# A change to a kernel

A Trainium2 kernel in Tile. Each change is traced through the code before it is run; then its result is given, and at the end why.

## The reference

~~~python
import numpy as np
def setup_inputs():
    batch, dim_i, dim_j, dim_k = 32, 256, 256, 128
    return {
        "x": np.random.randn(batch, dim_i).astype(np.float32),
        "y": np.random.randn(batch, dim_j).astype(np.float32),
        "weight": np.random.randn(dim_k, dim_i, dim_j).astype(np.float32),
    }
def reference(x: np.ndarray, y: np.ndarray, weight: np.ndarray) -> np.ndarray:
    return np.einsum('bi,bj,kij->bk', x, y, weight).astype(np.float32)
import numpy as _np_drawn
_drawn = setup_inputs
def setup_inputs():
    _np_drawn.random.seed(89404950)
    return _drawn()
~~~

## The kernel

This version passes the check below.

~~~python
from contextlib import ExitStack
import concourse.bass as bass
import concourse.tile as tile
from concourse import bass_utils, mybir
from concourse._compat import with_exitstack
UNITS = (
    tuple(range(0, 32, 4)),
    tuple(range(1, 32, 4)),
    (2, 10, 18, 26, 6, 22),
    (3, 11, 19, 27),
    (14, 30, 7),
    (15, 31),
    (23,),
)
LOADS = (
    (16,), (8, 24), (4, 12, 20, 28), tuple(range(1, 32, 4)), (2, 10, 18, 26),
    (6, 22), (3, 11, 19, 27), (14, 30), (7,), (15, 31),
)
LAST = ((0, 4), (4, 6), (6, 7), (7, 8))
BANKS = 8
@with_exitstack
def kernel_body(
    ctx: ExitStack,
    tc: tile.TileContext,
    x: bass.AP,
    y: bass.AP,
    weight: bass.AP,
    out: bass.AP,
):
    nc = tc.nc
    P = 128
    f32 = mybir.dt.float32
    bf16 = mybir.dt.bfloat16
    mult = mybir.AluOpType.mult
    add = mybir.AluOpType.add
    AX = mybir.AxisListType.X
    B, I = x.shape
    _, J = y.shape
    K, _, _ = weight.shape
    KK = P // B
    IP = P // KK
    IC = I // IP
    G = K // KK
    Q = P // 32
    assert KK * B == P and IP * KK == P and IC * IP == I and G * KK == K
    places = [g for unit in UNITS for g in unit]
    place_of = {g: i for i, g in enumerate(places)}
    assert sorted(places) == list(range(G)) and len(UNITS[-1]) == 1 and B == 32
    def sbuf(name, shape, dtype):
        return nc.alloc_sbuf_tensor(name, shape, dtype).ap()
    def rows_of(groups):
        step = G // len(groups)
        assert all(g == groups[0] + n * step for n, g in enumerate(groups))
        v = weight.rearrange("(u s) (ip ic) j -> s ip u (ic j)", s=step, ic=IC)
        return v[groups[0]]
    def w_of(groups):
        at = [place_of[g] for g in groups]
        step = at[1] - at[0] if len(at) > 1 else 1
        assert all(a == at[0] + n * step for n, a in enumerate(at))
        return w_sb[:, at[0]:at[-1] + 1:step, :]
    w_sb = sbuf("w_sb", [P, G, IC * J], bf16)
    w0 = sbuf("w0", [P, IC * J], f32)
    x_sb = sbuf("x_sb", [B, I], f32)
    y_sb = sbuf("y_sb", [B, J], f32)
    ident = sbuf("ident", [P, P], f32)
    mask = sbuf("mask", [P, KK], f32)
    yt = sbuf("yt", [B, J // 32, B], f32)
    y_rep = sbuf("y_rep", [B, J // 32, B, KK], f32)
    x_rep = sbuf("x_rep", [B, IC, IP, KK], f32)
    xt = sbuf("xt", [P, IC, B], f32)
    xblk = sbuf("xblk", [P, IC, B, KK], bf16)
    y4 = sbuf("y4", [P, J], f32)
    tmp = sbuf("tmp", [P, 2, max(map(len, UNITS)), J], f32)
    acc = sbuf("acc", [P, G], f32)
    ps = nc.alloc_psum_tensor("ps", [P, BANKS, 2, J], f32).ap()
    s_w = [nc.alloc_semaphore(f"w{load[0]}") for load in LOADS]
    sem_of = {g: s for s, load in zip(s_w, LOADS) for g in load}
    s_last = [nc.alloc_semaphore(f"wl{lo}") for lo, _ in LAST]
    s_w0 = nc.alloc_semaphore("w0f")
    s_x = nc.alloc_semaphore("x")
    s_y = nc.alloc_semaphore("y")
    s_pool = nc.alloc_semaphore("pool")
    s_act = nc.alloc_semaphore("act")
    s_pe = nc.alloc_semaphore("pe")
    s_dve = nc.alloc_semaphore("dve")
    s_fin = nc.alloc_semaphore("fin")
    s_out = nc.alloc_semaphore("out")
    sems = [*s_w, *s_last, s_w0, s_x, s_y, s_pool, s_act, s_pe, s_dve, s_fin]
    nums = [s.num for s in sems]
    assert nums == list(range(nums[0], nums[0] + len(nums)))
    for ins in (
        nc.sync.dma_start(out=w0, in_=rows_of((0,))).then_inc(s_w0, 16),
        nc.scalar.dma_start(out=x_sb, in_=x).then_inc(s_x, 16),
        nc.scalar.dma_start(out=y_sb, in_=y).then_inc(s_y, 16),
    ):
        tc.no_tile_sem_insts.add(ins.ins.name)
    tc.close()
    tc.compile()
    pool, act, v, pe, sp = nc.gpsimd, nc.scalar, nc.vector, nc.tensor, nc.sync
    for n, (load, s) in enumerate(zip(LOADS, s_w)):
        pool.dma_start(out=w_of(load), in_=rows_of(load)).then_inc(s, 16)
        if n == 1:
            pool.memset(ident, 0.0).then_inc(s_pool, 1)
            pool.affine_select(
                out=ident, in_=ident, compare_op=mybir.AluOpType.not_equal, fill=1.0,
                base=0, pattern=[[-1, P]], channel_multiplier=1,
            )._wait_ge(s_pool, 1).then_inc(s_pool, 1)
    for s, (lo, hi) in zip(s_last, LAST):
        pool.dma_start(
            out=w_sb[:, G - 1, lo * J:hi * J],
            in_=rows_of(UNITS[-1])[:, :, lo * J:hi * J],
        ).then_inc(s, 16)
    for h in range(2):
        lo, hi = h * IC * J // 2, (h + 1) * IC * J // 2
        c = act.copy(out=w_sb[:, place_of[0], lo:hi], in_=w0[:, lo:hi])
        if h == 0:
            c._wait_ge(s_w0, 16)
        c.then_inc(s_act, 1)
    n_dve = 0
    def done(ins):
        nonlocal n_dve
        n_dve += 1
        ins.then_inc(s_dve, 1)
        return n_dve
    t = done(v.tensor_copy(
        out=x_rep,
        in_=x_sb.rearrange("b (ip ic) -> b ic ip", ic=IC).unsqueeze(3)
        .to_broadcast([B, IC, IP, KK]),
    )._wait_ge(s_x, 16))
    for q in range(Q):
        c = v.transpose(
            out=xt[q * 32:(q + 1) * 32, :, :],
            in_=x_rep[:, :, q * IP // Q:(q + 1) * IP // Q, :],
        )
        if q == 0:
            c._wait_ge(s_dve, t)
        done(c)
    t = done(v.tensor_reduce(
        out=mask, in_=ident.rearrange("p (ip kk) -> p kk ip", kk=KK), axis=AX, op=add,
    )._wait_ge(s_pool, 2))
    for kk in range(KK):
        c = v.tensor_scalar(
            out=xblk[:, :, :, kk], in0=xt, scalar1=mask[:, kk:kk + 1],
            scalar2=None, op0=mult,
        )
        if kk == 0:
            c._wait_ge(s_dve, t)
        t_x = done(c)
    t = done(v.transpose(
        out=yt, in_=y_sb.rearrange("b (jb j) -> b jb j", j=32),
    )._wait_ge(s_y, 16))
    t = done(v.tensor_copy(
        out=y_rep, in_=yt.unsqueeze(3).to_broadcast([B, J // 32, B, KK]),
    )._wait_ge(s_dve, t))
    BQ = B // Q
    for q in range(Q):
        c = v.transpose(
            out=y4[q * 32:(q + 1) * 32, :].rearrange("p (jb j) -> p jb j", j=32),
            in_=y_rep[:, :, q * BQ:(q + 1) * BQ, :],
        )
        if q == 0:
            c._wait_ge(s_dve, t)
        t = done(c)
    v.wait_ge(s_dve, t)
    def product(out, lhsT, rhs, first, last, load):
        return pe.add_instruction(mybir.InstMatmult(
            name=nc.get_next_instruction_name(), engine=mybir.EngineType.PE,
            ins=[pe.lower_ap(rhs), pe.lower_ap(lhsT)], outs=[pe.lower_ap(out)],
            start_tensor_calc=first, stop_tensor_calc=last,
            tile_size=(P, P), tile_position=(0, 0), ldweights=load,
        ))
    pe.wait_ge(s_act, 2)
    pe.wait_ge(s_dve, t_x)
    at_dve = t_x
    n_pe = 0
    freed = [0] * BANKS
    landed = set()
    p0 = bank = 0
    held = None
    for u, unit in enumerate(UNITS):
        n_g = len(unit)
        n_b = (n_g + 1) // 2
        if bank + n_b > BANKS:
            bank = 0
        free = max(freed[bank:bank + n_b])
        if free > at_dve:
            pe.wait_ge(s_dve, free)
            at_dve = free
        up = (len(UNITS) - 1 - u) % 2 == 0
        order = range(IC) if up else range(IC - 1, -1, -1)
        for n_ic, ic in enumerate(order):
            for h in range(n_b):
                n = min(2, n_g - 2 * h)
                at = p0 + 2 * h
                need = [sem_of[g] for g in places[at:at + n] if g in sem_of]
                need = [s for n_s, s in enumerate(need)
                        if s.num not in landed and s not in need[:n_s]]
                if u == len(UNITS) - 1:
                    need = [s for s, (lo, _) in zip(s_last, LAST) if lo == ic]
                landed |= {s.num for s in need}
                for s in need[:-1]:
                    pe.wait_ge(s, 16)
                c = product(
                    ps[:, bank + h, :n, :],
                    xblk[:, ic, :, :].rearrange("p b kk -> p (b kk)"),
                    w_sb[:, at:at + n, ic * J:(ic + 1) * J],
                    first=(n_ic == 0), last=(n_ic == IC - 1), load=(held != ic),
                )
                held = ic
                if need:
                    c._wait_ge(need[-1], 16)
                if n_ic == IC - 1 and h == n_b - 1:
                    c.then_inc(s_pe, 1)
        n_pe += 1
        prod = tmp[:, u % 2, :n_g, :]
        sums = ps[:, bank:bank + n_b, :, :].rearrange("p a h j -> p (a h) j")[:, :n_g, :]
        if n_g > 1:
            t = done(v.tensor_tensor(
                out=prod, in0=sums, in1=y4.unsqueeze(1).to_broadcast([P, n_g, J]), op=mult,
            )._wait_ge(s_pe, n_pe))
            freed[bank:bank + n_b] = [t] * n_b
            lo = 0
            while lo < n_g:
                hi = lo + 1
                while hi < n_g and unit[hi] - unit[hi - 1] == unit[lo + 1] - unit[lo]:
                    hi += 1
                step = unit[lo + 1] - unit[lo] if hi - lo > 1 else 1
                c = v.tensor_reduce(
                    out=acc[:, unit[lo]:unit[hi - 1] + 1:step], in_=prod[:, lo:hi, :],
                    axis=AX, op=add,
                )
                if lo == 0:
                    c._wait_ge(s_dve, t)
                done(c)
                lo = hi
        else:
            done(v.tensor_tensor_reduce(
                out=prod[:, 0, :], in0=sums[:, 0, :], in1=y4, scale=1.0, scalar=0.0,
                op0=mult, op1=add, accum_out=acc[:, unit[0]:unit[0] + 1],
            )._wait_ge(s_pe, n_pe))
        bank += n_b
        p0 += n_g
    out_v = out.rearrange("b (kk g) -> b kk g", kk=KK)
    sp.dma_start(out=out_v, in_=acc)._wait_ge(s_dve, n_dve).then_inc(s_out, 16)
    sp.sem_inc(s_fin, 1)
    pool.wait_ge(s_fin, 1)
    pool.dma_reset(range(nums[0], nums[-1] + 1))
    pool.sem_clear(range(nums[0], nums[-1] + 1))
    sp.wait_ge(s_out, 16)
    sp.sem_clear(s_out)
_INS = ['x', 'y', 'weight']
_OUTS = [((32, 128), 'float32')]
def kernel(**inputs):
    import numpy as _np
    import concourse.bacc as _bacc
    import concourse.tile as _tile
    from concourse import mybir as _mybir
    from concourse.bass_utils import run_bass_kernel_spmd as _run
    nc = _bacc.Bacc("TRN2", target_bir_lowering=False, num_devices=1)
    arrays, args = {}, []
    for name in _INS:
        a = _np.ascontiguousarray(inputs[name])
        if a.dtype.kind in "iu":
            a = a.astype(_np.int64)
        arrays[f"in_{name}_dram"] = a
        args.append(nc.dram_tensor(f"in_{name}_dram", a.shape, _mybir.dt.from_np(a.dtype), kind="ExternalInput").ap())
    for i, (shape, dtype) in enumerate(_OUTS):
        dt = _mybir.dt.from_np(_np.dtype(dtype))
        args.append(nc.dram_tensor(f"out_{i}_dram", shape, dt, kind="ExternalOutput").ap())
    with _tile.TileContext(nc) as tc:
        kernel_body(tc, *args)
    r = _run(nc, [arrays], core_ids=[0])
    got = tuple(r.results[0][f"out_{i}_dram"] for i in range(len(_OUTS)))
    return got[0]
~~~

## The check

Each version is built for the chip and then run in the instruction-level simulator with its race detector on. The run must end, and the outputs must be finite and agree with the reference within bounds. A version can fail by a data race, a semaphore race, a deadlock, NaN or inf, wrong values, a read of memory that it has not written, or a refusal by the build. The simulator fills memory that was never written with NaN and refuses most reads of bytes that still belong to an earlier tile. Tile gives a tile its slot at its first write; tiles of one tag take their slots in the order in which the code first writes them, while other ready work may be reordered; a deadlock over slots is found when the kernel is built.

## Change 1, to the kernel above

~~~diff
--- before.py
+++ after.py
@@ -4,19 +4,28 @@
 from concourse import bass_utils, mybir
 from concourse._compat import with_exitstack
 UNITS = (
-    tuple(range(0, 32, 4)),
+    tuple(range(0, 32, 2)),
     tuple(range(1, 32, 4)),
-    (2, 10, 18, 26, 6, 22),
     (3, 11, 19, 27),
-    (14, 30, 7),
+    (7, 23),
     (15, 31),
-    (23,),
 )
 LOADS = (
-    (16,), (8, 24), (4, 12, 20, 28), tuple(range(1, 32, 4)), (2, 10, 18, 26),
-    (6, 22), (3, 11, 19, 27), (14, 30), (7,), (15, 31),
+    ((16,), 0, 8),
+    ((8, 24), 0, 8),
+    ((4, 12, 20, 28), 0, 8),
+    (tuple(range(2, 32, 4)), 0, 8),
+    (tuple(range(1, 32, 4)), 0, 8),
+    ((3, 11, 19, 27), 0, 8),
+    ((7, 23), 0, 4),
+    ((7, 23), 4, 8),
+    ((15, 31), 0, 3),
+    ((15, 31), 3, 5),
+    ((15, 31), 5, 6),
+    ((15,), 6, 8),
+    ((31,), 6, 7),
+    ((31,), 7, 8),
 )
-LAST = ((0, 4), (4, 6), (6, 7), (7, 8))
 BANKS = 8
 @with_exitstack
 def kernel_body(
@@ -45,7 +54,7 @@
     assert KK * B == P and IP * KK == P and IC * IP == I and G * KK == K
     places = [g for unit in UNITS for g in unit]
     place_of = {g: i for i, g in enumerate(places)}
-    assert sorted(places) == list(range(G)) and len(UNITS[-1]) == 1 and B == 32
+    assert sorted(places) == list(range(G)) and len(UNITS[-1]) == 2 and B == 32
     def sbuf(name, shape, dtype):
         return nc.alloc_sbuf_tensor(name, shape, dtype).ap()
     def rows_of(groups):
@@ -73,9 +82,11 @@
     tmp = sbuf("tmp", [P, 2, max(map(len, UNITS)), J], f32)
     acc = sbuf("acc", [P, G], f32)
     ps = nc.alloc_psum_tensor("ps", [P, BANKS, 2, J], f32).ap()
-    s_w = [nc.alloc_semaphore(f"w{load[0]}") for load in LOADS]
-    sem_of = {g: s for s, load in zip(s_w, LOADS) for g in load}
-    s_last = [nc.alloc_semaphore(f"wl{lo}") for lo, _ in LAST]
+    s_w = [nc.alloc_semaphore(f"w{n}") for n in range(len(LOADS))]
+    sem_of = {
+        (g, ic): s
+        for s, (groups, lo, hi) in zip(s_w, LOADS) for g in groups for ic in range(lo, hi)
+    }
     s_w0 = nc.alloc_semaphore("w0f")
     s_x = nc.alloc_semaphore("x")
     s_y = nc.alloc_semaphore("y")
@@ -85,7 +96,7 @@
     s_dve = nc.alloc_semaphore("dve")
     s_fin = nc.alloc_semaphore("fin")
     s_out = nc.alloc_semaphore("out")
-    sems = [*s_w, *s_last, s_w0, s_x, s_y, s_pool, s_act, s_pe, s_dve, s_fin]
+    sems = [*s_w, s_w0, s_x, s_y, s_pool, s_act, s_pe, s_dve, s_fin]
     nums = [s.num for s in sems]
     assert nums == list(range(nums[0], nums[0] + len(nums)))
     for ins in (
@@ -97,19 +108,17 @@
     tc.close()
     tc.compile()
     pool, act, v, pe, sp = nc.gpsimd, nc.scalar, nc.vector, nc.tensor, nc.sync
-    for n, (load, s) in enumerate(zip(LOADS, s_w)):
-        pool.dma_start(out=w_of(load), in_=rows_of(load)).then_inc(s, 16)
+    for n, ((groups, lo, hi), s) in enumerate(zip(LOADS, s_w)):
+        pool.dma_start(
+            out=w_of(groups)[:, :, lo * J:hi * J],
+            in_=rows_of(groups)[:, :, lo * J:hi * J],
+        ).then_inc(s, 16)
         if n == 1:
             pool.memset(ident, 0.0).then_inc(s_pool, 1)
             pool.affine_select(
                 out=ident, in_=ident, compare_op=mybir.AluOpType.not_equal, fill=1.0,
                 base=0, pattern=[[-1, P]], channel_multiplier=1,
             )._wait_ge(s_pool, 1).then_inc(s_pool, 1)
-    for s, (lo, hi) in zip(s_last, LAST):
-        pool.dma_start(
-            out=w_sb[:, G - 1, lo * J:hi * J],
-            in_=rows_of(UNITS[-1])[:, :, lo * J:hi * J],
-        ).then_inc(s, 16)
     for h in range(2):
         lo, hi = h * IC * J // 2, (h + 1) * IC * J // 2
         c = act.copy(out=w_sb[:, place_of[0], lo:hi], in_=w0[:, lo:hi])
@@ -179,7 +188,8 @@
     held = None
     for u, unit in enumerate(UNITS):
         n_g = len(unit)
-        n_b = (n_g + 1) // 2
+        last = u == len(UNITS) - 1
+        n_b = n_g if last else n_g // 2
         if bank + n_b > BANKS:
             bank = 0
         free = max(freed[bank:bank + n_b])
@@ -188,56 +198,50 @@
             at_dve = free
         up = (len(UNITS) - 1 - u) % 2 == 0
         order = range(IC) if up else range(IC - 1, -1, -1)
-        for n_ic, ic in enumerate(order):
-            for h in range(n_b):
-                n = min(2, n_g - 2 * h)
-                at = p0 + 2 * h
-                need = [sem_of[g] for g in places[at:at + n] if g in sem_of]
-                need = [s for n_s, s in enumerate(need)
-                        if s.num not in landed and s not in need[:n_s]]
-                if u == len(UNITS) - 1:
-                    need = [s for s, (lo, _) in zip(s_last, LAST) if lo == ic]
-                landed |= {s.num for s in need}
-                for s in need[:-1]:
-                    pe.wait_ge(s, 16)
-                c = product(
-                    ps[:, bank + h, :n, :],
-                    xblk[:, ic, :, :].rearrange("p b kk -> p (b kk)"),
-                    w_sb[:, at:at + n, ic * J:(ic + 1) * J],
-                    first=(n_ic == 0), last=(n_ic == IC - 1), load=(held != ic),
-                )
-                held = ic
-                if need:
-                    c._wait_ge(need[-1], 16)
-                if n_ic == IC - 1 and h == n_b - 1:
-                    c.then_inc(s_pe, 1)
-        n_pe += 1
+        steps = [(ic, h, n_g // n_b * h) for ic in order for h in range(n_b)]
+        if last:
+            steps = steps[:12] + [(6, 0, 0), (7, 0, 0), (6, 1, 1), (7, 1, 1)]
+        for n_step, (ic, h, o) in enumerate(steps):
+            n = n_g // n_b
+            need = []
+            for g in unit[o:o + n]:
+                s = sem_of.get((g, ic))
+                if s is not None and s.num not in landed:
+                    landed.add(s.num)
+                    need.append(s)
+            for s in need[:-1]:
+                pe.wait_ge(s, 16)
+            c = product(
+                ps[:, bank + h, :n, :],
+                xblk[:, ic, :, :].rearrange("p b kk -> p (b kk)"),
+                w_sb[:, p0 + o:p0 + o + n, ic * J:(ic + 1) * J],
+                first=(ic == order[0]), last=(ic == order[-1]), load=(held != ic),
+            )
+            held = ic
+            if need:
+                c._wait_ge(need[-1], 16)
+            if n_step == len(steps) - 1 or (last and n_step == len(steps) - 3):
+                n_pe += 1
+                c.then_inc(s_pe, 1)
         prod = tmp[:, u % 2, :n_g, :]
-        sums = ps[:, bank:bank + n_b, :, :].rearrange("p a h j -> p (a h) j")[:, :n_g, :]
-        if n_g > 1:
+        if last:
+            sums = ps[:, bank:bank + n_g, 0, :]
+        else:
+            sums = ps[:, bank:bank + n_b, :, :].rearrange("p a h j -> p (a h) j")
+        if not last:
             t = done(v.tensor_tensor(
                 out=prod, in0=sums, in1=y4.unsqueeze(1).to_broadcast([P, n_g, J]), op=mult,
             )._wait_ge(s_pe, n_pe))
             freed[bank:bank + n_b] = [t] * n_b
-            lo = 0
-            while lo < n_g:
-                hi = lo + 1
-                while hi < n_g and unit[hi] - unit[hi - 1] == unit[lo + 1] - unit[lo]:
-                    hi += 1
-                step = unit[lo + 1] - unit[lo] if hi - lo > 1 else 1
-                c = v.tensor_reduce(
-                    out=acc[:, unit[lo]:unit[hi - 1] + 1:step], in_=prod[:, lo:hi, :],
-                    axis=AX, op=add,
-                )
-                if lo == 0:
-                    c._wait_ge(s_dve, t)
-                done(c)
-                lo = hi
+            done(v.tensor_reduce(
+                out=acc[:, unit[0]:unit[-1] + 1:unit[1] - unit[0]], in_=prod, axis=AX, op=add,
+            )._wait_ge(s_dve, t))
         else:
-            done(v.tensor_tensor_reduce(
-                out=prod[:, 0, :], in0=sums[:, 0, :], in1=y4, scale=1.0, scalar=0.0,
-                op0=mult, op1=add, accum_out=acc[:, unit[0]:unit[0] + 1],
-            )._wait_ge(s_pe, n_pe))
+            for n, g in enumerate(unit):
+                done(v.tensor_tensor_reduce(
+                    out=prod[:, n, :], in0=sums[:, n, :], in1=y4, scale=1.0, scalar=0.0,
+                    op0=mult, op1=add, accum_out=acc[:, g:g + 1],
+                )._wait_ge(s_pe, n_pe - 1 + n))
         bank += n_b
         p0 += n_g
     out_v = out.rearrange("b (kk g) -> b kk g", kk=KK)
~~~

### Trace

1. Hunks in order.
- `UNITS`: five units of 16, 8, 4, 2, 2 groups; touches `place_of`, banks, the size of `tmp`.
- `LOADS`: 14 entries with an `ic` range; `LAST` removed.
- The assert wants a last unit of 2.
- `s_w` has 14 semaphores; `sem_of` is keyed by `(g, ic)`; `s_last` leaves `sems`.
- Pool DMAs slice `w_of` and `rows_of` by columns; the `LAST` loop goes.
- `n_b` differs for the last unit; `steps` replaces the loop nest; `s_pe` gains an increment.
- `sums`, one `tensor_reduce` per unit, two `tensor_tensor_reduce` in the last unit.

2. Constants: B=32, KK=4, IP=32, IC=8, G=32, J=256. Places: even group g at g/2 (0..15); 1,5,…,29 at 16..23; 3,11,19,27 at 24..27; 7,23 at 28,29; 15,31 at 30,31. All 32 groups appear once.

3. Do the asserts in `rows_of` and `w_of` hold? `rows_of` needs step `G // len(groups)`.
- (8,24): step 16, places 4,12.
- (4,12,20,28): step 8, places 2,6,10,14.
- (2,6,…,30): step 4, places 1,3,…,15.
- (1,5,…,29): step 4, places 16..23.
- (3,11,19,27): step 8. (7,23) and (15,31): step 16. Singles: step 32.
The view is `[ip, u, (ic j)]` after `v[groups[0]]`, three dims, so `[:, :, lo * J:hi * J]` is valid on both sides. The casting f32→bf16 DMAs stay on the GpSimd queue, where the Trainium skill ("DMA: Bandwidth & Descriptors") requires a cast to be issued. Nothing trips.

4. Is every `(g, ic)` loaded? Group 0 comes from `act.copy` under `pe.wait_ge(s_act, 2)`. Even groups: 16; 8,24; 4,12,20,28; 2,6,…,30, which makes 15. Groups 7,23: ic 0–4 and 4–8. Group 15: 0–3, 3–5, 5–6, 6–8. Group 31: 0–3, 3–5, 5–6, 6–7, 7–8. The ranges are complete and disjoint, and each DMA has its own semaphore, raised by 16 once.

5. SBUF: `tmp` grows to 2×16×256×4 = 32768 B. `w_sb` 131072, `w0` 8192, `x_rep` 4096, `y_rep` 4096, `xblk` 2048, the rest under 8 KiB. The total is near 188 KiB against about 208 KiB usable, so it fits.

6. Banks and `freed`. Let D be `n_dve` after the prologue.
- u=0: `n_b`=8, banks 0–7, `free`=0. `tensor_tensor` is D+1, reduce D+2, `freed`=[D+1]×8, `bank`=8.
- u=1: `n_b`=4, 8+4>8, `bank`=0. `pe.wait_ge(s_dve, D+1)`. Banks 0–3, `freed[0:4]`=D+3, `bank`=4.
- u=2: `n_b`=2, banks 4–5, `free`=D+1, equal to `at_dve`, already waited. `freed[4:6]`=D+5.
- u=3: `n_b`=1, bank 6, `free`=D+1. `freed[6]`=D+7, `bank`=7.
- u=4: `n_b`=2, 7+2>8, banks 0–1, `free`=D+3, PE waits for it.
Can PE write a bank that DVE still reads? During u=2 DVE reads 0–3 while PE writes 4–5; during u=3 DVE may read 0–5 while PE writes 6; during u=4 DVE may read 4–6 while PE writes 0–1. Every reuse sits behind the wait on the last reader.

7. Load waits on PE. u=0 is `up` (4%2=0), ic=0 first: h=0 covers groups 0,2 and needs `s_w[3]`; h=1 (4,6) needs `s_w[2]`; h=2 (8,10) `s_w[1]`; h=4 (16,18) `s_w[0]`. u=1 runs down from ic=7 and waits on `s_w[4]`; u=2 on `s_w[5]`. u=3 runs down ((4−3)%2=1): ic=7 waits on `s_w[7]`, ic=3 on `s_w[6]`. u=4 is up: (0,0) `s_w[8]`, (3,0) `s_w[9]`, (5,0) `s_w[10]`, (6,0) `s_w[11]`, (6,1) `s_w[12]`, (7,1) `s_w[13]`. `landed` skips only semaphores that an earlier matmul waited on, and matmuls start in program order. All 14 are waited once; each is raised by a DMA with no wait of its own, and the one wait between them on the Pool queue, `affine_select`'s `_wait_ge(s_pool, 1)`, is met by Pool's own earlier memset, so no cycle forms.

8. Accumulation flags. `first=(ic == order[0])` is ic=0 for up units and ic=7 for down units. Each unit holds one group of matmuls per bank, output 2×256 = 512 fp32, one bank. In u=4, `n`=1, `o`=h; `steps[:12]` is ic 0..5 for h=0,1, then (6,0),(7,0),(6,1),(7,1). Bank 0 gets ic 0..7 of place 30, bank 1 of place 31. The Trainium skill ("PSUM — Partial Sum Buffer") says a first matmul clears bits only in its own bank, so the two open groups leave each other alone.

9. Are the stationary weights right under `load=(held != ic)`? At unit borders: u=0 ends on 7, u=1 starts on 7; u=1 ends on 0, u=2 starts on 0; u=2→u=3 on 7; u=3→u=4 on 0. The tail 6,7,6,7 changes ic each step, so each loads. `held` follows issue order exactly.

10. `s_pe` counts. u=0..3 raise it once each: 1..4, waited as `n_pe`. u=4 has 16 steps: `n_step`=13 is (7,0,0), the last write to bank 0, value 5; `n_step`=15 gives 6. The waits are `n_pe - 1 + n` = 5 and 6. Does the read of bank 0 at value 5 collide? PE then writes only bank 1. The Trainium skill ("TensorE: Matmul & The Clock Gate") states that matmuls start and end in program order, so value 5 covers all of bank 0. `sums = ps[:, 0:2, 0, :]` reads the half that `:n` wrote; the other half is not read.

11. `tensor_tensor` for u=0 reads all 8 banks, 4096 fp32 per partition, one PSUM input. The rearrange `(a h)` merges contiguous dims, `n_g`=16 matches `prod`, and place order equals unit order. The passing version spans 4 banks; the Trainium skill says trn2 reads several banks in one instruction. No printed line limits the count.

12. `acc` slices: `0:31:2` (16), `1:30:4` (8), `3:28:8` (4), `7:24:16` (2), then columns 15 and 31. All 32 columns are written once. Each reduce waits `s_dve` ≥ t for its product.

13. `tmp` slot reuse. u=2 writes slot 0, read by reduce D+2. Is that read finished? Reduce D+4 waits for D+3; the VectorE queue is strict FIFO and its `s_dve` count reaching D+3 includes D+2, and the u=2 product is issued after D+4. u=3 against D+4: reduce D+6 waits for D+5, same chain. u=4 writes slot 0 rows 0,1, read by D+6; D+8 waited for D+7. The two `tensor_tensor_reduce` write different rows and different `acc` columns. Closed by the waits on t.

14. Tail. The output DMA waits for `n_dve`=D+10, which follows `s_pe`=6 and so every PE wait. `s_w` is still allocated contiguously before `s_w0`, so the `nums` assert holds and the clear follows `s_fin`.

15. No fault found in loads, banks, counts or values; precision is unchanged. The riskiest new access is the read of bank 0 while PE still writes bank 1, closed by `n_step == len(steps) - 3` with `_wait_ge(s_pe, n_pe - 1 + n)`. The residual risk is a builder limit on the 8-bank read. The forecast is a pass.

Verdict before the run: it passes the check (chance of passing: 88 in 100).

### Result

The version passed the check.

## Why change 1 passed

A near version failed with a data race:

~~~text
PsumBankConflict: PSUM bank conflict (core 0): DVE READ(ps) and the earlier PE WRITE(ps) both use PSUM bank 0, partitions 0-31, and nothing orders them: the earlier instruction is PE instruction #130 and engine DVE is only synchronized with PE instructions through #128.
Prior Instruction I-270 :  PE Matmult wait:S[w15]>=16 out=[dt.float32@ps_set+256:[[4096, 128], [1, 256]]] in=[dt.bfloat16@w_sb_set+65280:[[65536, 128], [1, 256]], dt.bfloat16@xblk_set+896:[[1024, 128], [1, 128]]] start_tensor_calc=False stop_tensor_calc=True tile_size=(128, 128) tile_position=(0, 0) ldweights=True  update:S[pe]++1
[cut]
~~~

From that version to this one (the hunks that bear on the fault; 3 others are left out):

~~~diff
--- before.py
+++ after.py
@@ -192,5 +189,6 @@
     for u, unit in enumerate(UNITS):
         n_g = len(unit)
-        n_b = (n_g + 1) // 2
+        last = u == len(UNITS) - 1
+        n_b = n_g if last else n_g // 2
         if bank + n_b > BANKS:
             bank = 0
@@ -201,11 +199,9 @@
         up = (len(UNITS) - 1 - u) % 2 == 0
         order = range(IC) if up else range(IC - 1, -1, -1)
-        steps = [
-            (ic, h, 2 * h, min(2, n_g - 2 * h)) for ic in order for h in range(n_b)
-        ]
-        last = u == len(UNITS) - 1
+        steps = [(ic, h, n_g // n_b * h) for ic in order for h in range(n_b)]
         if last:
-            steps = steps[:6] + [(6, 0, 0, 1), (7, 0, 0, 1), (6, 0, 1, 1), (7, 0, 1, 1)]
-        for n_step, (ic, h, o, n) in enumerate(steps):
+            steps = steps[:12] + [(6, 0, 0), (7, 0, 0), (6, 1, 1), (7, 1, 1)]
+        for n_step, (ic, h, o) in enumerate(steps):
+            n = n_g // n_b
             need = []
             for g in unit[o:o + n]:
@@ -217,9 +213,8 @@
                 pe.wait_ge(s, 16)
             c = product(
-                ps[:, bank + h, o - 2 * h:o - 2 * h + n, :],
+                ps[:, bank + h, :n, :],
                 xblk[:, ic, :, :].rearrange("p b kk -> p (b kk)"),
                 w_sb[:, p0 + o:p0 + o + n, ic * J:(ic + 1) * J],
-                first=(n_step < n_b), last=(n_step >= len(steps) - n_b),
-                load=(held != ic),
+                first=(ic == order[0]), last=(ic == order[-1]), load=(held != ic),
             )
             held = ic
@@ -230,5 +225,8 @@
                 c.then_inc(s_pe, 1)
         prod = tmp[:, u % 2, :n_g, :]
-        sums = ps[:, bank:bank + n_b, :, :].rearrange("p a h j -> p (a h) j")[:, :n_g, :]
+        if last:
+            sums = ps[:, bank:bank + n_g, 0, :]
+        else:
+            sums = ps[:, bank:bank + n_b, :, :].rearrange("p a h j -> p (a h) j")
         if not last:
             t = done(v.tensor_tensor(
~~~

The last unit is where the change could most easily have broken. There VectorE starts on group 15 while TensorE still accumulates group 31: `n_step == len(steps) - 3` raises `s_pe` to 5 two matmuls before the end, and the first `tensor_tensor_reduce` waits only for `n_pe - 1 + n` = 5.

This is safe because of `n_b = n_g if last else n_g // 2`, the tail `(6, 1, 1), (7, 1, 1)` and the output `ps[:, bank + h, :n, :]`. Group 15 lies in bank 0 and group 31 in bank 1, and `sums = ps[:, bank:bank + n_g, 0, :]` reads them there.

The near version had `n_b = (n_g + 1) // 2` = 1 and the tail `(6, 0, 1, 1), (7, 0, 1, 1)`, so both groups shared one bank. Its message shows it: `I-270` writes `ps_set+256`, the second half of bank 0, and is PE instruction #130, while DVE is synchronized only through #128, the same gap of two. The reader is likely the first `tensor_tensor_reduce`; the message is cut before naming it.

The rule is in the Trainium skill ("PSUM — Partial Sum Buffer"): two engines on one bank and quadrant collide even at different addresses. The message agrees with it. The passing version was not run on a chip.

The trace in hindsight. Step 10 decided it: at value 5 PE writes only bank 1, which steps 6 and 8 had placed. One count is off: the sizes in step 5 add up to 188,048 bytes, about 184 KiB and not 188 KiB; its conclusion that they fit stands. Step 13 holds by counting: until reduce D+4 starts, only D+3 increments of `s_dve` have been issued, so the count can reach D+3 only when reduce D+2 has finished too. The run raised no race on `tmp`, which agrees. The doubt of steps 11 and 15, a builder limit on the `tensor_tensor` read of all 8 banks, is settled: the kernel built and ran.

To carry over. When a change lets VectorE read a PSUM result before TensorE has finished the unit, list the bank and quadrant of every matmul issued after the increment that the read waits on; none may be the bank and quadrant being read, even at other columns, unless TensorE first waits for that read.
